# A change to a kernel

A Trainium2 kernel in raw Bass. Each change is traced through the code before it is run; then its result is given, and at the end why.

## The inputs

From the reference program:

~~~python
D_MODEL = 1024
BATCH = 1
SEQ = 2048
DEPTH = 1
D_MIX = D_MODEL
POOL_WINDOWS = (2, 4, 8, 16)
N_POOL_GROUPS = len(POOL_WINDOWS)
POOL_WIDTH = D_MIX // 4
POOL_GROUP = POOL_WIDTH // N_POOL_GROUPS
DIFF_WIDTH = D_MIX // 2
DIFF_HEAD_DIM = 64
DIFF_HEADS = DIFF_WIDTH // (2 * DIFF_HEAD_DIM)
SB_WIDTH = D_MIX - POOL_WIDTH - DIFF_WIDTH
SB_HEAD_DIM = 64
SB_HEADS = SB_WIDTH // SB_HEAD_DIM
D_IN = POOL_WIDTH + 3 * DIFF_WIDTH + 3 * SB_WIDTH
D_FF = -(-(8 * D_MODEL) // (3 * 256)) * 256
Q_BLOCK = 128
EPS = 1e-6
_first_inputs = first_inputs
_narrow_inputs = first_inputs
CHUNK = 128
MIX_WIDTH = D_MODEL
GMLP_WIDTH = MIX_WIDTH // 2
GMLP_GROUP_DIM = 128
N_GMLP_GROUPS = GMLP_WIDTH // GMLP_GROUP_DIM
RET_WIDTH = MIX_WIDTH - GMLP_WIDTH
RET_HEAD_DIM = 128
N_RET_HEADS = RET_WIDTH // RET_HEAD_DIM
ROPE_THETA = 10000.0
PROJ_SIZES = [GMLP_WIDTH, GMLP_WIDTH, GMLP_WIDTH, RET_WIDTH, RET_WIDTH, RET_WIDTH, RET_WIDTH]
PROJ_WIDTH = sum(PROJ_SIZES)
def setup_inputs(seed=0):
    out = dict(first_inputs(seed))
    for name, value in second_inputs(seed + 1).items():
        if name != "x":
            out[name + "_2"] = value
    return out
def setup_inputs(seed=0):
    import zlib
    import numpy as np
    out = dict(_drawn_inputs(seed))
    spreads = {}
    factors = {'lam_q1': 8.0, 'g_pre_2': 2.8, 'ret_gn_g_2': 2.67}
    for name, (base, spread) in spreads.items():
        noise = np.random.default_rng([zlib.crc32(name.encode()), seed]).standard_normal(out[name].shape)
        drawn = base * np.exp(spread * noise) if base else spread * noise
        out[name] = __import__('jax').numpy.asarray(drawn.astype(out[name].dtype))
    for name, factor in factors.items():
        out[name] = (out[name] * factor).astype(out[name].dtype)
    return out
~~~

## The kernel

This version passes the check below. Parts that the changes do not touch are left out, as marked.

~~~python
import itertools
import math
from collections import deque
from contextlib import ExitStack
import numpy as np
import concourse.bass as bass
from concourse import mybir
F32 = mybir.dt.float32
FR = mybir.dt.float32r
I32 = mybir.dt.int32
BF = mybir.dt.bfloat16
ACT = mybir.ActivationFunctionType
ALU = mybir.AluOpType
AX = mybir.AxisListType.X
S = 2048
D = 1024
CT = 512
NC = S // CT
# ... lines 19 to 55 left out
    for _ in range(3):
# ... lines 57 to 65 left out
    def inc(self, name, event, by=1):
        if name not in self.sems:
            self.sems[name] = self.ctx.enter_context(self.nc.semaphore(name))
        self.count[name] = self.count.get(name, 0) + by
        self.at[event] = (name, self.count[name])
        return self.sems[name], by
    def landed(self, name, event):
        return self.inc(name, event, 16)
# ... lines 74 to 80 left out
        self.engine, self.sig, self.seen = engine, sig, {}
    def wait_ge(self, *event):
        if isinstance(self.engine, Counting):
            return
        name, value = self.sig.at[event]
        if self.seen.get(name, 0) < value:
            self.engine.wait_ge(self.sig.sems[name], value)
            self.seen[name] = value
class Ring:
    def __init__(self, n, held=()):
        self.held = [()] * n
        self.n = 0
        for i, h in enumerate(held):
            self.held[i] = tuple(h)
    def take(self, *freed):
        i = self.n % len(self.held)
        self.n += 1
        before, self.held[i] = self.held[i], freed
        return i, before
    def skip(self, n):
        self.n += n
    def all_held(self):
        return tuple(e for h in self.held for e in h)
# ... lines 104 to 130 left out
KEPT = 2 * NC * len(blocks_in())
SPLIT = KEPT + 2 * len(blocks_chunk())
# ... lines 133 to 144 left out
def order_of_work():
    steps = []
    do = steps.append
# ... lines 148 to 153 left out
    def rstd(stream, key, n, c0, width, after, src="ss"):
# ... lines 155 to 157 left out
    def projections():
        bank = Ring(4)
# ... lines 160 to 173 left out
        def flush(held=0, kps=range(4)):
# ... lines 175 to 221 left out
        def norm_scale(nm, c, g, engines, after=()):
# ... lines 223 to 232 left out
        def f_block(w, rd, first, done, joint=False, ready=False):
# ... lines 234 to 267 left out
        def t_block(ws, rd, dones, ahead=None, parts=(range(8),), ready=False):
            for g in range(2):
                if g and late:
                    flush(0, (3,) if ready else range(4))
                for w, done in zip(ws, dones):
                    u = unit()
                    b, before = bank.take(done("frees", g, u, None))
                    for v in range(2):
# ... lines 276 to 284 left out
                        last = ahead and g and w == ws[-1]
# ... lines 286 to 349 left out
        for _ in range(2):
# ... lines 351 to 356 left out
        ada = itertools.chain(ada_steps(), gw_steps())
# ... lines 358 to 370 left out
        for c in range(NC):
            rd = ("n1", c)
            late.append(lambda held, kps, c=c, rd=rd, free=big_free[1]: turn_round(rd, 1, scaled("n1", c, 1), "n1", free, None, held, kps))
            for nblk, (kind, c0, idx) in enumerate(blocks_in()):
                w = next_weights((c, nblk) != (0, 0))
                if (c, nblk) == (0, 0):
                    first_norm(1)
                    split_half()
# ... lines 379 to 385 stand in the diff
                    for cost in t_block([w], rd, [done], turn_next(c) if nblk == 9 else None):
                        if nblk >= 1 and (c, nblk) >= (0, 4):
                            next(ada, None)
                        yield cost
                    us = mm["n"] - 2, mm["n"] - 1
                else:
                    def done(what, f, u, b):
                        nonlocal us_all
                        if what == "frees":
                            return ("uc", u) if kind == "u" else ("ql", u)
# ... lines 396 to 453 left out
        for c in range(NC):
# ... lines 455 to 534 left out
            for kind, g in ffn_order():
                if kind == "g":
                    w = next_weights()
                    held = []
# ... lines 539 to 627 left out
            def ret_turn(h, buf):
                def turned():
                    nonlocal ret_after
                    _, before = turns.take(("rq", c, h))
                    _, before2 = keys.take(("rk", c, h))
                    do(("ret_turn", c, h, buf, before + before2, ret_after or small_first))
                    ret_after = (("ro", c, h),)
                return turned
            def ret_steps(h, bufs, toks):
                def scores():
                    _, before = turns.take(("rm", c, h))
                    _, before2 = keys.take(("rst", c, h, 3))
                    do(("ret_scores", c, h, bufs, before + before2, toks[1]))
                def out():
                    _, before = turns.take(("rc", c, h))
                    _, before2 = keys.take(("rc", c, h))
                    do(("ret_out", c, h, bufs, before + before2))
                def gate():
# ... lines 646 to 665 left out
            for nun, (kind, idx, req) in enumerate(units):
                bufs, last, own = [], [], deque()
                count, total = 0, 8 * len(req)
                ends = nun == len(units) - 1
                def taken(i):
# ... lines 671 to 677 left out
                    gate = kind == "g" and i == 2
# ... lines 679 to 743 left out
            def out_taken(i):
                def done(what, tile, u, b):
# ... lines 746 to 751 left out
                    if i and tile % 2:
                        rstd("proj", ("out", c, g), 2, 2 * g, 1024, [("sq", "out", c, s) for s in (2 * g, 2 * g + 1)])
                        for s in (2 * g, 2 * g + 1):
# ... lines 755 to 757 left out
                            if c < NC - 1:
                                stored_out.append(("load_x", "y", c + 1, s, (("fz", c, s),)))
                            after(8 if c < NC - 1 else 0, *stored_out)
# ... lines 761 to 763 left out
            ahead = (lambda kps: turn_round(("y", c + 1), 0, (("y", c + 1, 0),), "y", big_free[0], None, 2, kps)) if c < NC - 1 else None
            yield from t_wide(wide_weights(), rd, out_taken(1), ahead)
            rows_free = (("fy", c, 3),)
# ... lines 767 to 777 stand in the diff
        loaded = {"k": 0, "v": 0, "q": 0}
        released = {"k": [], "v": [], "q": []}
        kslot, vslot, qslot = {}, {}, {}
        order = {"k": (kslot, blocks_kv, 4), "v": (vslot, blocks_kv, 4), "q": (qslot, tiles, 3)}
# ... lines 782 to 813 left out
        def in_halves(n, fn, first=False):
# ... lines 815 to 823 left out
        def scores(c, x, r):
            b, before = sring.take(("ex", x["x"], r) if x["j"] < 4 else ("sz", x["x"], r))
            do(("scores", c, x["x"], r, x["j"], x["qt"], x["kb"], x["w"], kslot[c, x["j"], x["kb"]],
                qslot[c, x["j"], x["qt"]], b, before))
            if r:
                if x["qt"] == 3:
                    released["k"].append(("sc", x["x"], r))
                if x["last"]:
                    released["q"].append(("sc", x["x"], r))
                load_ahead()
# ... lines 834 to 843 stand in the diff
                    load_ahead()
                if x["last"]:
# ... lines 846 to 852 stand in the diff
            j, qt = x["j"], x["qt"]
            do(("fold_out", c, x["x"], r, j, qt, fold_after[qt % 2]))
            fold_after[qt % 2] = (("ot", c, j, qt),)
            def turn_back():
                _, before = tring.take(("o2", c, j, qt))
                do(("turn_out", c, j, qt, before))
                do(("take_turned", c, j, qt, ob_after[j % 2]))
                if qt == 3:
# ... lines 861 to 870 stand in the diff
        m_after = {m: () for m in range(4)}
        for c in range(NC):
            yield "proj", c
# ... lines 874 to 877 left out
            def soft_exp(x, r):
# ... lines 879 to 892 left out
            for j in range(4):
                for qt in range(4):
                    tile = []
                    for kb in range(nc):
                        x = dict(j=j, qt=qt, g=4 * j + qt, kb=kb, w=CT if kb < c else 128 * qt + 128, first=kb == 0,
                                 last=kb == c, x=xid, p=[], b=[])
                        xid += 1
                        m = x["g"] % 4
                        for r in range(2):
# ... lines 902 to 904 left out
                            if r == 0:
                                tile.append(x)
                                if x["last"]:
# ... lines 908 to 910 left out
                                in_halves(2 * lag + 2, lambda x=x: weigh(c, x, 0, 128), True)
                            yield from half(softmax_cost(c, x["w"]) / 2)
            while any(soon):
# ... lines 914 to 919 stand in the diff
            def sb_scan(x, carry):
                x["c"], cbefore = cslot.take(("sz", x["x"], x["r"]))
                do(("sb_scan", x["x"], x["r"], x["w"], x["b"], x["a"], x["c"], cbefore, x["first"],
                    None if x["first"] else (carry["x"], carry["c"])))
            behind = {}
            for j in (4, 5):
                for qt in range(4):
                    for kb in range(nc)[::-1]:
                        for r in range(2):
                            x = dict(j=j, qt=qt, kb=kb, w=CT if kb < c else 128 * qt + 128, first=kb == c, last=kb == 0, x=xid, r=r)
                            x["b"] = scores(c, x, r)
                            sb_logs(x)
                            in_halves(1, lambda x=x, carry=behind.get(r): sb_scan(x, carry))
                            in_halves(3, lambda x=x: do(("sb_weights", x["x"], x["r"], x["w"], x["a"])))
# ... lines 934 to 936 left out
                            for _ in range(2):
                                yield from half(sticks_cost(c, x["w"]) / 2)
                        xid += 1
# ... lines 940 to 945 stand in the diff
    pace = [1.0]
    wants = [None]
    rate = sum(attention_cost(c) for c in range(NC)) / 1940.0
# ... lines 949 to 974 left out
        if start is None and kv_first and 0 in proj_done:
# ... lines 976 to 978 left out
    for _, late_steps in chores:
        steps.extend(late_steps)
    return steps
def build(nc, I, const, out, scr):
    with ExitStack() as ctx:
        def sbt(name, n, dt=F32, stack=ctx):
            return stack.enter_context(nc.sbuf_tensor(name, [128, n], dt))
# ... lines 986 to 989 left out
        with ExitStack() as lay:
            W5 = sbt("W5", 2048, FR, lay)
        RAW = sbt("RAW", 3072)
        CB = sbt("CB", 640)
        ST = sbt("ST", 512)
        GROW = sbt("GROW", 256)
        ROW = sbt("ROW", 1024)
        SM = sbt("SM", 592)
        with ExitStack() as lay:
            KV = sbt("KV", 8192, FR, lay)
# ... lines 1000 to 1005 stand in the diff
            STG = sbt("STG", 4096, FR, lay)
        with ExitStack() as lay:
            AT = sbt("AT", 4096, FR, lay)
        GB = sbt("GB", 4608)
        PS = [ctx.enter_context(nc.psum_tensor(f"PS{i}", [128, 512], F32)) for i in range(8)]
# ... lines 1011 to 1050 left out
        ACC = KVF[:, 4096:7168]
        ADA = [KVF[:, 7168:8192], KVF[:, 2048:3072]]
        ONEM = KVF[:, 3072:3200]
        NU = CT + 16
        pua = [XH[:, NU * f:NU * f + NU] for f in range(2)]
# ... lines 1056 to 1062 stand in the diff
        def ev(i):
            return GB[:, 2048 + 256 * i:2048 + 256 * i + 256]
        gwraw, gwmade = GB[:, 4352:4480], GB[:, 4480:4608]
# ... lines 1066 to 1088 left out
        def stage(s):
            return STG[:, 1024 * s:1024 * s + 512], STG[:, 1024 * s + 512:1024 * s + 1024]
        def keys_of(kb):
            return KV[:, 2048 * kb:2048 * kb + 1024]
        def values_of(kb):
            return KV[:, 2048 * kb + 1024:2048 * kb + 2048]
        def queries(s):
# ... lines 1096 to 1101 stand in the diff
            return PP[:, 3072 + 256 * (qt % 2):3328 + 256 * (qt % 2)]
        def gated(s):
            return XS[:, 512 * s:512 * s + 512]
# ... lines 1105 to 1108 left out
        def outs_of(j):
            return OB[:, 512 * (j % 2):512 * (j % 2) + 512]
# ... lines 1111 to 1124 left out
        inc, landed = sig.inc, sig.landed
        def tensor_program(pe):
# ... lines 1127 to 1162 left out
            def gemm_w(u, w, t, j, b, before, rd):
# ... lines 1164 to 1166 left out
                qh, ql = half_of(2 * w + j)
# ... lines 1168 to 1189 left out
            def turn_x(rd, g, ks, b, before, made, kind, free, evs):
                for e in before + made:
                    on.wait_ge(*e)
                on.wait_ge("first")
# ... lines 1194 to 1212 left out
            def scores(c, x, r, j, qt, kb, w, ks, q, b, before):
                for e in before:
                    on.wait_ge(*e)
                on.wait_ge("k", c, j, kb)
# ... lines 1217 to 1222 left out
            def turn_p(x, r, w, p, made, bbefore):
                on.wait_ge(*made)
                for e in bbefore:
                    on.wait_ge(*e)
                src = probs(p)
# ... lines 1228 to 1250 stand in the diff
                on.wait_ge("th", x, r)
                on.wait_ge("tl", x, r)
                vv = values_of(vs).rearrange("p (t r m) -> p t r m", t=4, r=2)
                pp = turned_both(s)
                o = PS[7][:, 256 * r:256 * r + 256].rearrange("p (a q) -> p a q", a=2)
                for i in range(w // 128):
                    m = pe.matmul(o, vv[:, i, r, :], pp[:, :, 128 * i:128 * i + 128],
                                  start=first and i == 0 and r == 0, stop=last and i == w // 128 - 1, skip_group_check=True)
                m.then_inc(*inc("weighed", ("pv", x, r)))
            def turn_out(c, j, qt, before):
                on.wait_ge("of", c, j, qt)
# ... lines 1262 to 1266 left out
            def ada_cols(b, before):
                for e in before:
                    on.wait_ge(*e)
                for n in range(2):
                    on.wait_ge("ada", 7, n)
# ... lines 1272 to 1275 left out
            def ada_rows(bb):
                on.wait_ge("ada", 7, 2)
# ... lines 1278 to 1336 left out
        def scalar_program(act):
# ... lines 1338 to 1344 left out
            def split_w(n, slot_free):
# ... lines 1346 to 1348 left out
                act.activation(half_of(n)[0], rawp(n), ACT.Copy).then_inc(*inc("w_hi", ("w_hi", n)))
            def square(nm, c, t, src, to, col, after):
                for e in after:
                    on.wait_ge(*e)
                dst = junk if to == "junk" else xs[:, t, :]
# ... lines 1354 to 1381 left out
            def turn_x(rd, g, ks, b, before, made, kind, free, evs):
                for e in free:
                    on.wait_ge(*e)
                for i, k in enumerate(ks):
                    hi = bigh[:, k, 256 * g:256 * g + 256]
# ... lines 1387 to 1390 left out
                    else:
# ... lines 1392 to 1394 left out
                        else:
                            on.wait_ge("first")
# ... lines 1397 to 1400 left out
                            m = act.activation(hi, src, ACT.Identity, scale=scale_col(kind, k))
                    m.then_inc(*inc("x_hi", ("xh", rd, g, k)))
            def store_qk(c, u, kind, b, s, sbefore, ft):
                on.wait_ge("mm", u)
                for e in sbefore:
                    on.wait_ge(*e)
                act.activation(stage(s)[0], PS[b][:, :], ACT.Identity,
                               scale=0.125 if kind == "q" else 1.0).then_inc(*inc("qkv_hi", ("qh", u)))
            def store_v(c, u, b, s, sbefore, ft, g):
# ... lines 1410 to 1416 stand in the diff
            def put_qk(c, u, kind, s, ft):
                on.wait_ge("qh", u)
                on.wait_ge("ql", u)
                for a, src in enumerate(stage(s)):
                    for r in range(2):
                        rows = src[64 * r:64 * r + 64, :].bitcast(F32)
                        if kind == "q":
                            act.dma_start(QS[ft, 4 * c:4 * c + 4, :, a, r, :].rearrange("q d t -> d q t"),
                                          rows.rearrange("d (q t) -> d q t", q=4)).then_inc(*landed(f"s_st{s}", ("qst", u)))
                        else:
# ... lines 1427 to 1440 stand in the diff
            def soft_exp(x, r, m, kb, w, b, s, before, m_after):
                nm, sm, _ = norm_cols(m, 4 * r + kb, 1)
                on.wait_ge("mx", x, r)
# ... lines 1444 to 1446 left out
            def soft_factors(c, g, m, nk, x):
# ... lines 1448 to 1451 left out
                                   bias=SC2[:, 4 * m + r:4 * m + r + 1]).then_inc(*inc("p_factor", ("gf", c, g, r)))
            def split_p(x, r, w, s, sbefore):
                on.wait_ge("tp", x, r)
# ... lines 1455 to 1460 stand in the diff
                for e in before:
                    on.wait_ge(*e)
                act.activation(a, PS[4 + b][:, 0:w], ACT.Abs).then_inc(*inc("sb_log", ("sab", x, r)))
# ... lines 1464 to 1467 left out
            def sb_weights(x, r, w, a_):
# ... lines 1469 to 1471 left out
            def head_square(c, j, made, used):
                n = 4 if j < 4 else 8
                en = 512 // n
# ... lines 1475 to 1484 left out
            def gate(c, held, s, before):
# ... lines 1486 to 1491 left out
            def up(c, u, b, s, f, gu, a, at_free):
                on.wait_ge("up", u)
                for e in at_free:
                    on.wait_ge(*e)
                act.activation(at[a][:, 0, f, :], gated(s), ACT.Copy).then_inc(*inc("act_hi", ("ah", u)))
            def ada(g, n, na):
# ... lines 1498 to 1507 left out
            def take_p(u, b, buf, g, after):
# ... lines 1509 to 1511 left out
                act.activation(pbv(buf)[:, 2 * g:2 * g + 2, :], two(b), ACT.Copy).then_inc(*inc("p_taken", ("pc", u)))
# ... lines 1513 to 1524 left out
            def ret_turn(c, h, B, before, read):
# ... lines 1526 to 1528 left out
                act.activation(qT, PS[2][:, :], ACT.Copy).then_inc(*inc("ret_qk", ("rq", c, h)))
                act.activation(kT, PS[3][:, :], ACT.Copy).then_inc(*inc("ret_qk", ("rk", c, h)))
            def take_o(c, u, b, t, n0, after):
                on.wait_ge("mm", u)
                for e in after:
                    on.wait_ge(*e)
# ... lines 1535 to 1541 stand in the diff
                    mine[kind](*a)
        def vector_program(dve):
            on = Waits(dve, sig)
            def start():
                dve.memset(ONE, 1.0).then_inc(*inc("lam_step", ("one",)))
            def constants():
# ... lines 1548 to 1550 left out
                dve.reduce_sum(LAME[:, 0:1], LAMV[:, 0:64], AX).then_inc(*inc("lam_step", ("lam1",)))
# ... lines 1552 to 1555 left out
                dve.reduce_sum(LAME[:, 1:2], LAMV[:, 0:64], AX).then_inc(*inc("lam_step", ("lam2",)))
# ... lines 1557 to 1562 left out
            def rstd(key, n, c0, width, after, src, used):
# ... lines 1564 to 1567 left out
                dve.tensor_scalar(v, s, 1.0 / width, EPS, ALU.mult, ALU.add).then_inc(*inc("norm_step", ("var",) + key))
# ... lines 1569 to 1573 left out
                dve.tensor_scalar(t, t, -0.5, 1.5, ALU.mult, ALU.add).then_inc(*inc("norm_step", ("y3",) + key))
# ... lines 1575 to 1589 left out
            def rstd_pair(c, g, used):
# ... lines 1591 to 1596 left out
                dve.tensor_scalar(v1, s1, 1.0 / 1024, EPS, ALU.mult, ALU.add).then_inc(*inc("norm_step", ("v1",) + key))
                dve.tensor_scalar(tv, s2, 1.0 / 1024, None, ALU.mult).then_inc(*inc("norm_step", ("v2",) + key))
                on.wait_ge("v2", *key)
                dve.scalar_tensor_tensor(v2, v1, EPS, tv, ALU.mult, ALU.add).then_inc(*inc("norm_step", ("var",) + key))
# ... lines 1601 to 1605 left out
                dve.tensor_scalar(t_, t_, -0.5, 1.5, ALU.mult, ALU.add).then_inc(*inc("norm_step", ("y3",) + key))
# ... lines 1607 to 1616 left out
            def turn_x(rd, g, ks, b, before, made, kind, free, evs):
                los = [bigl[:, k, 256 * g:256 * g + 256] for k in ks]
                his = [bigh[:, k, 256 * g:256 * g + 256].bitcast(F32) for k in ks]
                if kind == "pre":
                    on.wait_ge("xp", rd, g, ks[-1])
                    on.wait_ge("mod")
                    for i, k in enumerate(ks):
                        for e in evs[i][1]:
                            on.wait_ge(*e)
                        dve.tensor_scalar(ev(evs[i][0]), PS[b][:, 256 * i:256 * i + 256], GPC[:, k:k + 1], SHC[:, k:k + 1], ALU.mult,
                                          ALU.add).then_inc(*inc("x_out", ("xe", rd, g, k)))
# ... lines 1628 to 1639 left out
            def store_u(c, u, b, s, sbefore, f):
                on.wait_ge("mm", u)
                for e in sbefore:
                    on.wait_ge(*e)
                dve.tensor_copy(stage(s)[0].bitcast(F32), PS[b][:, :]).then_inc(*inc("u_out", ("uc", u)))
            def store_qk(c, u, kind, b, s, sbefore, ft):
                hi, lo = stage(s)
                on.wait_ge("qh", u)
# ... lines 1648 to 1653 stand in the diff
            def pool_load(c, u_stored, free):
                for e in free:
                    on.wait_ge(*e)
                dve.memset(pw, 0.0).then_inc(*inc("pool_step", ("pwz", c)))
            def pool_sums(c, f):
# ... lines 1659 to 1664 left out
                    while w < hi_w:
                        dst, s0 = pbuf[(n + 1) % 2], 2 * w - 1
                        if n:
                            on.wait_ge("ps", c, f, n, 0)
                        dve.tensor_tensor(dst[:, s0:NU], src[:, s0:NU], src[:, s0 - w:NU - w],
                                          ALU.add).then_inc(*inc("pool_step", ("ps", c, f, n + 1, 0)))
# ... lines 1671 to 1673 left out
                        for part, at_w in enumerate((lo_w, hi_w)):
                            if w == at_w:
                                on.wait_ge("ps", c, f, n, 0)
                                rows = slice(64 * part, 64 * part + 64)
                                dve.tensor_copy(pl[rows, :], dst[rows, 16:NU]).then_inc(*inc("pool_step", ("pc", c, f, part)))
# ... lines 1679 to 1687 left out
            def pool_mix(c, f, b, before):
                on.wait_ge("pm", c, f)
                dve.tensor_copy(pua[f][:, 0:CT], PS[b][:, :]).then_inc(*inc("pool_out", ("po", c, f)))
            def soft_max(x, r, m, kb, w, b, last, m_after):
                on.wait_ge("sc", x, r)
                nm, _, _ = norm_cols(m, 4 * r + kb, 1)
# ... lines 1694 to 1699 left out
                dve.tensor_reduce(nm, PS[4 + b][:, 0:w], AX, ALU.max, negate=True).then_inc(*inc("row_max", ("mx", x, r)))
            def soft_factors(c, g, m, nk, x):
# ... lines 1702 to 1704 left out
                dve.tensor_reduce(sc[:, 0:2], nm, AX, ALU.min).then_inc(*inc("soft_step", ("gm", c, g)))
            def soft_finish(c, g, m, nk):
# ... lines 1707 to 1711 left out
                dve.reduce_sum(sc[:, 2:4], sm, AX).then_inc(*inc("soft_step", ("g2", c, g)))
# ... lines 1713 to 1718 left out
            def combine(x, c, g, m, kb, w, p):
                q = 8 * m + kb + 4
                on.wait_ge("pw", x)
                on.wait_ge("g5", c, g)
                dve.scalar_tensor_tensor(probs(p[0])[:, 0:w], probs(p[1])[:, 0:w], MX[:, q:q + 1], probs(p[0])[:, 0:w], ALU.mult,
                                         ALU.add).then_inc(*inc("combined", ("cmb", x)))
            def split_p(x, r, w, s, sbefore):
# ... lines 1726 to 1738 stand in the diff
                on.wait_ge("pv", x, r)
                for e in before:
                    on.wait_ge(*e)
                dve.tensor_reduce(dst, src.rearrange("p r a q -> p r q a"), AX, ALU.add).then_inc(*inc("o_step", ("of", c, j, qt)))
            def take_turned(c, j, qt, O_before):
                dst = outs_of(j)[:, 128 * qt:128 * qt + 128].rearrange("p (r e) -> p r e", r=2)
                src = PS[6][:, 0:256].rearrange("p (r a e) -> p r a e", r=2, a=2)
                on.wait_ge("ot", c, j, qt)
                for e in O_before:
                    on.wait_ge(*e)
                dve.tensor_reduce(dst, src.rearrange("p r a e -> p r e a"), AX, ALU.add).then_inc(*inc("o_step", ("o2", c, j, qt)))
            def sb_scan(x, r, w, b, a_, cs, cbefore, first, carry):
# ... lines 1751 to 1753 left out
                dve.scalar_tensor_tensor(a, z, 0.0, a, ALU.max, ALU.add).then_inc(*inc("sb_step", ("sp", x, r)))
# ... lines 1755 to 1767 left out
                dve.tensor_tensor_scan(o[:, ::-1], ONE.broadcast_to([128, w]), a[:, ::-1], init, ALU.mult,
                                       ALU.add).then_inc(*inc("sb_step", ("ss", x, r)))
# ... lines 1770 to 1776 left out
            def add_out(c, u, b, t, n0):
                on.wait_ge("mm", u)
                on.wait_ge("x", "y", c, t)
                dst = xh[:, t, n0:n0 + 512]
                dve.tensor_tensor(dst, PS[b][:, :], dst, ALU.add).then_inc(*inc("residual", ("res", u)))
            def up(c, u, b, s, f, gu, a, at_free):
                on.wait_ge("mm", u)
                on.wait_ge("sg", gu)
                dve.tensor_tensor(gated(s), PS[b][:, :], gated(s), ALU.mult).then_inc(*inc("upped", ("up", u)))
# ... lines 1786 to 1790 left out
            def ada(g, n, na):
# ... lines 1792 to 1794 left out
                if g == 0:
                    dve.tensor_scalar(acc, a, CC[:, 0:1], None, ALU.mult).then_inc(*inc("ada_step", ("ada", g, n)))
                else:
                    on.wait_ge("ada", g - 1, n)
                    dve.scalar_tensor_tensor(acc, a, CC[:, g:g + 1], acc, ALU.mult, ALU.add).then_inc(*inc("ada_step", ("ada", g, n)))
            def ada_cols(b, before):
# ... lines 1801 to 1803 left out
                dve.tensor_tensor(SHC, SHC, MODC[:, 0:8], ALU.add).then_inc(*inc("ada_step", ("shc",)))
                dve.tensor_tensor(SCC, SCC, MODC[:, 8:16], ALU.add).then_inc(*inc("ada_step", ("scc0",)))
# ... lines 1806 to 1965 left out
        def gpsimd_program(pool):
            on = Waits(pool, sig)
            def split_w(n, slot_free):
                on.wait_ge("w_hi", n)
                for i in range(2):
                    hi, lo = [a[:, 512 * i:512 * i + 512] for a in half_of(n)]
                    pool.tensor_tensor(lo, rawp(n)[:, 512 * i:512 * i + 512], hi.bitcast(F32),
                                       ALU.subtract).then_inc(*inc("w_lo", ("w_lo", n, i)))
            def turn_x(rd, g, ks, b, before, made, kind, free, evs):
# ... lines 1975 to 1977 left out
                hi, lo = bigh[:, k, 256 * g:256 * g + 256], bigl[:, k, 256 * g:256 * g + 256]
# ... lines 1979 to 1991 left out
            def up(c, u, b, s, f, gu, a, at_free):
                hi, lo = at[a][:, 0, f, :], at[a][:, 1, f, :]
# ... lines 1994 to 2004 left out
        def sync_program(sp):
# ... lines 2006 to 2008 left out
            def constants_first(i):
                if i:
                    sp.dma_start(G1C, col(I["norm1_g"][0, :]), allow_slow_non_contiguous=True).then_inc(*landed("s_first", ("first",)))
                else:
                    sp.dma_start(CB[:, :], const[:, 0:640]).then_inc(*landed("s_first", ("first",)))
# ... lines 2014 to 2025 left out
            def constants():
# ... lines 2027 to 2030 left out
                for f in range(2):
                    sp.dma_start(US[f, :, 0:16], GB[:, 4096:4112]).then_inc(*landed("s_us", ("zero", f)))
# ... lines 2033 to 2052 left out
            def keep_w(n):
                on.wait_ge("w_lo", n, 1)
                s = half_place(n)
                sp.dma_start(WS[n - KEPT, :, :], place_of(n).bitcast(F32)).then_inc(*landed(f"s_keep{s}", ("kept", n)))
            def fetch_w(n, after):
                for e in after:
                    on.wait_ge(*e)
                first = KEPT + (n - KEPT) % (SPLIT - KEPT)
                on.wait_ge("kept", first)
                s = half_place(n)
                sp.dma_start(place_of(n).bitcast(F32), WS[first - KEPT, :, :]).then_inc(
                    *landed(f"s_fetch{s}", ("fetched", n)))
            def pool_load(c, u_stored, free):
# ... lines 2066 to 2072 left out
                for f in range(2):
                    sp.dma_start(pua[f], US[f, :, CT * c:CT * c + NU]).then_inc(*landed("s_u", ("ul", c, f)))
                sig.at["pwl", c] = sig.at["ul", c, 1]
            def pool_store(c):
                for f in range(2):
                    on.wait_ge("po", c, f)
                    sp.dma_start(ys_v[:, 4 * c:4 * c + 4, 128 * f:128 * f + 128],
                                 pua[f][:, 0:CT].rearrange("p (t e) -> p t e", t=4)).then_inc(*landed("s_us", ("pst", c)))
            def load_k(c, j, kb, s, after):
                for e in after:
                    on.wait_ge(*e)
                sp.dma_start(keys_of(s).bitcast(F32), KS[j, kb, :, :, :].rearrange("p r t -> p (r t)")).then_inc(
                    *landed(f"s_k{s}", ("k", c, j, kb)))
# ... lines 2086 to 2093 stand in the diff
                for d in range(2):
                    sp.dma_start(queries(s)[64 * d:64 * d + 64, :].bitcast(F32),
                                 QS[j, 4 * c + qt, :, :, :, :].rearrange("d a r t -> d (a r t)")).then_inc(
                                     *landed(f"s_q{s}", ("q", c, j, qt)))
            def store_head(c, j):
                on.wait_ge("fm", c, j)
                sp.dma_start(ys_v[:, 4 * c:4 * c + 4, 256 + 128 * j:384 + 128 * j],
                             outs_of(j).rearrange("p (t e) -> p t e", t=4)).then_inc(*landed(f"s_o{j % 2}", ("yst", c, j)))
# ... lines 2102 to 2106 left out
            def load_ada(g, n, na):
                if na >= 2:
                    on.wait_ge("ada", (na - 2) // 3, (na - 2) % 3)
# ... lines 2110 to 2114 left out
            def ada_rows(bb):
                on.wait_ge("gp", 1)
                sp.dma_start(GP[0:1, :], ROW[0:1, :]).then_inc(*landed("s_gp", ("gps",)))
# ... lines 2118 to 2122 left out
            def load_tables(c, after):
# ... lines 2124 to 2130 left out
                sp.dma_start(GB[:, 4096:4608], GWS[:, :, :].rearrange("p g t -> p (g t)")).then_inc(*landed("s_r2", ("r2l", c)))
# ... lines 2132 to 2135 left out
            def store_tables():
                on.wait_ge("cs")
                for i, a in enumerate((cos_all, sin_all)):
                    sp.dma_start(TB[i, :, :], a).then_inc(*landed("s_tab", ("tables",)))
# ... lines 2140 to 2143 left out
            def make_gw(g, b, before):
                on.wait_ge("gwm", g)
                sp.dma_start(GWS[:, g, :], gwmade).then_inc(*landed("s_gws", ("gws", g)))
# ... lines 2147 to 2180 left out
        def _(e):
            tensor_program(e)
        @block.scalar
        def _(e):
            scalar_program(e)
        @block.vector
        def _(e):
            vector_program(e)
        @block.gpsimd
        def _(e):
            gpsimd_program(e)
        @block.sync
        def _(e):
# ... lines 2194 to 2197 left out
def kernel(**inputs):
# ... lines 2199 to 2202 left out
    for name in _INS:
        a = np.ascontiguousarray(inputs[name])
        arrays[f"in_{name}"] = a
        aps[name] = nc.dram_tensor(f"in_{name}", a.shape, mybir.dt.from_np(a.dtype), kind="ExternalInput").ap()
    arrays["shape_constants"] = shape_constants()
# ... lines 2208 to 2214 stand in the diff
    r = run_bass_kernel_spmd(nc, [arrays], core_ids=[0])
    return r.results[0]["out_0"]
~~~

## The check

Each version is built for the chip and then run in the instruction-level simulator with its race detector on. The run must end, and the outputs must be finite and agree with the reference within bounds. A version can fail by a data race, a semaphore race, a deadlock, NaN or inf, wrong values, a read of memory that it has not written, or a refusal by the build. The simulator fills memory that was never written with NaN and refuses most reads of bytes that still belong to an earlier tile.

## Change 1, to the kernel above

~~~diff
--- before.py
+++ after.py
@@ -379,7 +379,7 @@
                 if kind == "v":
                     def done(what, g, u, b):
                         if what == "frees":
-                            return ("ql", u)
+                            return ("ql" if idx == 2 else "qh", u)
                         s, before = staged.take(("qst", u))
                         do(("store_v", c, u, b, s, before, 2 * idx, g))
                         put_later(("put_v", c, u, s, 2 * idx, g))
@@ -767,11 +767,12 @@
             pace[0] = 1.0
             gb_free = tuple(("out", c, t) for t in range(4)) + (("sq", "out", c, 3),)
     def attention():
-        sring, tring, oring = Ring(2), Ring(1), Ring(1)
+        sring, tring, oring = Ring(2), Ring(1), Ring(4)
         pch = Ring(10, [(("tables",),)] * 10)
-        pt = Ring(2)
+        pt = Ring(4)
         ob_after = [(), ()]
         fold_after = [(), ()]
+        in_bank = {}
         heads = [(c, j) for c in range(NC) for j in range(6)]
         tiles = [(c, j, qt) for c, j in heads for qt in range(4)]
         blocks_kv = [(c, j, kb) for c, j in heads for kb in (range(c + 1) if j < 4 else range(c, -1, -1))]
@@ -834,10 +835,11 @@
             return b
         def weigh(c, x, r, en):
             o_before = ()
+            j, qt = x["j"], x["qt"]
             if x["first"] and r == 0:
-                _, o_before = oring.take(("o2" if en == 128 else "of", c, x["j"], x["qt"]))
-            do(("pv" if en == 128 else "pv_sb", c, x["x"], r, x["j"], x["qt"], x["kb"], x["w"], x["s"], vslot[c, x["j"], x["kb"]], en, x["first"],
-                x["last"], o_before))
+                in_bank[j, qt], o_before = oring.take(("o2" if en == 128 else "of", c, j, qt))
+            do(("pv" if en == 128 else "pv_sb", c, x["x"], r, j, qt, x["kb"], x["w"], x["s"], vslot[c, j, x["kb"]], in_bank[j, qt],
+                x["first"], x["last"], o_before))
             if r == 128 // en - 1:
                 if x["qt"] == 3:
                     released["v"].append(("pv", x["x"], r))
@@ -846,7 +848,7 @@
                     take = take_out if en == 128 else fold_out
                     (take(c, x, r, en) if c == 0 else in_halves(1, lambda: take(c, x, r, en), True))
         def take_out(c, x, r, en):
-            do(("take_out", c, x["x"], r, x["j"], x["qt"], en, ob_after[x["j"] % 2]))
+            do(("take_out", c, x["x"], r, x["j"], x["qt"], in_bank[x["j"], x["qt"]], ob_after[x["j"] % 2]))
             if x["qt"] == 3:
                 in_halves(1, lambda: finish_head(c, x["j"]))
         def fold_out(c, x, r, en):
@@ -861,10 +863,10 @@
                     in_halves(1, lambda: finish_head(c, j))
             in_halves(FB, turn_back)
         def turn(x, r, src, made):
-            b, bbefore = tring.take(("tl", x["x"], r))
+            b, bbefore = tring.take(("tl", x["x"], r) if x["j"] > 3 else ("tw", x["x"]))
             x["s"], sbefore = pt.take(("pv", x["x"], r))
             do(("turn_p", x["x"], r, x["w"], src, made, bbefore))
-            do(("split_p", x["x"], r, x["w"], x["s"], sbefore))
+            do(("split_p" if x["j"] > 3 else "keep_p", x["x"], r, x["w"], x["s"], sbefore))
         yield "proj", 0
         load_ahead()
         yield 8.0
@@ -914,6 +916,8 @@
                 yield from half(0.8)
             aslot, cslot = Ring(6, pch.held[:6]), Ring(3, pch.held[7:])
             fold_after[0] = fold_after[1] = pch.held[6]
+            pt = Ring(2, [pt.held[2 * i] + pt.held[2 * i + 1] for i in range(2)])
+            oring = Ring(1, [oring.all_held()])
             def sb_logs(x):
                 x["a"], before = aslot.take(("tp", x["x"], x["r"]))
                 do(("sb_logs", x["x"], x["r"], x["w"], x["b"], x["a"], before))
@@ -940,6 +944,8 @@
             while any(soon):
                 yield from half(0.8)
             pch = Ring(10, aslot.held + [fold_after[0] + fold_after[1]] + cslot.held)
+            pt = Ring(4, [pt.held[i // 2] for i in range(4)])
+            oring = Ring(4, oring.held * 4)
             att_done.add(c)
     proj, att = projections(), attention()
     spent = {"proj": 0.0, "att": 0.0, "paced": 0.0}
@@ -1000,6 +1006,8 @@
         KVF = sbt("KVF", 8192)
         QQ = sbt("QQ", 1536, FR)
         PP = sbt("PP", 5120)
+        with ExitStack() as lay:
+            PTW = sbt("PTW", 2048, F32, lay)
         PT = sbt("PT", 2048, FR)
         OB = sbt("OB", 1024)
         with ExitStack() as lay:
@@ -1056,7 +1064,7 @@
         pbuf = [XH[:, NU * (2 + f):NU * (3 + f)] for f in range(2)]
         pls = [XH[:, 4 * NU + CT * f:4 * NU + CT * f + CT] for f in range(2)]
         pw = XH[:, 4096 - 256:4096]
-        QS, KS, VS, US, YS, GP, GWS, WS, TB = [scr[n] for n in ("QS", "KS", "VS", "US", "YS", "GP", "GWS", "WS", "TB")]
+        QS, KS, VS, VW, US, YS, GP, GWS, WS, TB = [scr[n] for n in ("QS", "KS", "VS", "VW", "US", "YS", "GP", "GWS", "WS", "TB")]
         x_v = I["x"][0, :, :].rearrange("(t p) d -> p t d", p=128)
         o_v = out[0, :, :].rearrange("(t p) d -> p t d", p=128)
         ys_v = YS.rearrange("(t p) d -> p t d", p=128)
@@ -1096,6 +1104,10 @@
             return QQ[:, 512 * s:512 * s + 512]
         def turned(s):
             return PT[:, 1024 * s:1024 * s + 512], PT[:, 1024 * s + 512:1024 * s + 1024]
+        def whole(s):
+            return PTW[:, 512 * s:512 * s + 512]
+        def whole_values_of(kb):
+            return KVF[:, 2048 * kb + 1024:2048 * kb + 1536]
         def turned_both(s):
             return PT[:, 1024 * s:1024 * s + 1024].rearrange("p (a t) -> p a t", a=2)
         def folded(qt):
@@ -1228,23 +1240,17 @@
                 for i in range(w // 128):
                     m = pe.transpose(PS[6][:, 128 * i:128 * i + 128], src[:, 128 * i:128 * i + 128], ident)
                 m.then_inc(*inc("p_turned", ("tp", x, r)))
-            def pv(c, x, r, j, qt, kb, w, s, vs, en, first, last, o_before):
+            def pv(c, x, r, j, qt, kb, w, s, vs, ob, first, last, o_before):
                 on.wait_ge("v", c, j, kb)
                 for e in o_before:
                     on.wait_ge(*e)
-                on.wait_ge("th", x, r)
-                on.wait_ge("tl", x, r)
-                vv = values_of(vs).rearrange("p (t a e) -> p t a e", t=4, a=2)
-                hi, lo = turned(s)
-                e0 = en * r
-                o = PS[7][:, 128 * r:128 * r + 2 * en]
+                on.wait_ge("tw", x)
+                vv = whole_values_of(vs).rearrange("p (t e) -> p t e", t=4)
                 for i in range(w // 128):
-                    pe.matmul(o, hi[:, 128 * i:128 * i + 128], vv[:, i, :, e0:e0 + en], start=first and i == 0 and r == 0,
-                              stop=False, skip_group_check=True)
-                    m = pe.matmul(o[:, 0:en], lo[:, 128 * i:128 * i + 128], vv[:, i, 0, e0:e0 + en], start=False,
+                    m = pe.matmul(PS[7][:, 128 * ob:128 * ob + 128], whole(s)[:, 128 * i:128 * i + 128], vv[:, i, :], start=first and i == 0,
                                   stop=last and i == w // 128 - 1, skip_group_check=True)
                 m.then_inc(*inc("weighed", ("pv", x, r)))
-            def pv_sb(c, x, r, j, qt, kb, w, s, vs, en, first, last, o_before):
+            def pv_sb(c, x, r, j, qt, kb, w, s, vs, ob, first, last, o_before):
                 on.wait_ge("v", c, j, kb)
                 for e in o_before:
                     on.wait_ge(*e)
@@ -1410,7 +1416,8 @@
                 on.wait_ge("mm", u)
                 for e in sbefore:
                     on.wait_ge(*e)
-                act.activation(stage(s)[0], PS[b][:, :], ACT.Copy).then_inc(*inc("qkv_hi", ("qh", u)))
+                to = stage(s)[0] if ft == 4 else stage(s)[0].bitcast(F32)
+                act.activation(to, PS[b][:, :], ACT.Copy).then_inc(*inc("qkv_hi", ("qh", u)))
             def put_u(c, u, s, f):
                 on.wait_ge("uc", u)
                 act.dma_start(US[f, :, 16 + CT * c:16 + CT * c + CT], stage(s)[0].bitcast(F32)).then_inc(*landed(f"s_st{s}", ("ust", u)))
@@ -1427,14 +1434,16 @@
                             act.dma_start(KS[ft, c, 64 * a:64 * a + 64, r, :], rows).then_inc(*landed(f"s_st{s}", ("qst", u)))
             def put_v(c, u, s, ft, g):
                 on.wait_ge("qh", u)
+                if ft < 4:
+                    for f in range(2):
+                        view = stage(s)[0].rearrange("p (u n) -> p u n", u=2)[:, :, 128 * f:128 * f + 128]
+                        act.dma_start(VW[ft + f, c, :, 2 * g:2 * g + 2, :], view.bitcast(F32)).then_inc(*landed(f"s_st{s}", ("qst", u)))
+                    return
                 on.wait_ge("ql", u)
                 for a, src in enumerate(stage(s)):
                     for f in range(2):
                         view = src.rearrange("p (u n) -> p u n", u=2)[:, :, 128 * f:128 * f + 128]
-                        if ft < 4:
-                            act.dma_start(VS[ft + f, c, :, 2 * g:2 * g + 2, a, :], view.bitcast(F32)).then_inc(*landed(f"s_st{s}", ("qst", u)))
-                            continue
-                        by_head = VS[ft + f, c, :, :, :, :].rearrange("p t a e -> p (t a e)").rearrange("p (t r a e) -> p t r a e", t=4, r=2, a=2)
+                        by_head = VS[f, c, :, :, :, :].rearrange("p t a e -> p (t a e)").rearrange("p (t r a e) -> p t r a e", t=4, r=2, a=2)
                         for i in range(2):
                             act.dma_start(by_head[:, 2 * g + i, :, a, :],
                                           view[:, i, :].rearrange("p (r e) -> p r e", r=2).bitcast(F32)).then_inc(*landed(f"s_st{s}", ("qst", u)))
@@ -1455,6 +1464,11 @@
                 for e in sbefore:
                     on.wait_ge(*e)
                 act.activation(turned(s)[0][:, 0:w], PS[6][:, 0:w], ACT.Copy).then_inc(*inc("p_hi", ("th", x, r)))
+            def keep_p(x, r, w, s, sbefore):
+                on.wait_ge("tp", x, r)
+                for e in sbefore:
+                    on.wait_ge(*e)
+                act.activation(whole(s)[:, 0:w], PS[6][:, 0:w], ACT.Copy).then_inc(*inc("p_hi", ("tw", x)))
             def sb_logs(x, r, w, b, a_, before):
                 a = probs(a_)[:, 0:w]
                 on.wait_ge("sc", x, r)
@@ -1535,7 +1549,7 @@
                 act.activation(og[:, t, n0:n0 + 512], PS[b][:, :], ACT.Copy).then_inc(*inc("o_taken", ("oc", u)))
             mine = dict(start=start, constants=constants, split_w=split_w, square=square, rstd=rstd, rstd_pair=rstd_pair, scale=scale,
                         turn_x=turn_x, store_qk=store_qk, store_v=store_v, put_u=put_u, put_qk=put_qk, put_v=put_v,
-                        soft_exp=soft_exp, soft_factors=soft_factors, split_p=split_p, sb_logs=sb_logs, sb_weights=sb_weights, head_square=head_square, gate=gate, up=up, ada=ada,
+                        soft_exp=soft_exp, soft_factors=soft_factors, split_p=split_p, keep_p=keep_p, sb_logs=sb_logs, sb_weights=sb_weights, head_square=head_square, gate=gate, up=up, ada=ada,
                         rotary_tables=rotary_tables, take_p=take_p, take_g=take_g, ret_gate=ret_gate, ret_turn=ret_turn, take_o=take_o)
             for kind, *a in steps:
                 if kind in mine:
@@ -1648,6 +1662,8 @@
                 dve.scalar_tensor_tensor(lo, PS[b][:, :], 0.125 if kind == "q" else 1.0, hi.bitcast(F32), ALU.mult,
                                          ALU.subtract).then_inc(*inc("qkv_lo", ("ql", u)))
             def store_v(c, u, b, s, sbefore, ft, g):
+                if ft < 4:
+                    return
                 hi, lo = stage(s)
                 on.wait_ge("qh", u)
                 dve.tensor_tensor(lo, PS[b][:, :], hi.bitcast(F32), ALU.subtract).then_inc(*inc("qkv_lo", ("ql", u)))
@@ -1726,13 +1742,12 @@
                 hi, lo = [a[:, 0:w] for a in turned(s)]
                 on.wait_ge("th", x, r)
                 dve.tensor_tensor(lo, PS[6][:, 0:w], hi.bitcast(F32), ALU.subtract).then_inc(*inc("p_lo", ("tl", x, r)))
-            def take_out(c, x, r, j, qt, en, O_before):
-                dst = outs_of(j)[:, 128 * qt:128 * qt + 128]
-                src = PS[7][:, 0:256].rearrange("p (a e) -> p e a", a=2)
+            def take_out(c, x, r, j, qt, ob, O_before):
                 on.wait_ge("pv", x, r)
                 for e in O_before:
                     on.wait_ge(*e)
-                dve.tensor_reduce(dst, src, AX, ALU.add).then_inc(*inc("o_step", ("o2", c, j, qt)))
+                dve.tensor_copy(outs_of(j)[:, 128 * qt:128 * qt + 128],
+                                PS[7][:, 128 * ob:128 * ob + 128]).then_inc(*inc("o_step", ("o2", c, j, qt)))
             def fold_out(c, x, r, j, qt, before):
                 dst = folded(qt).rearrange("p (r q) -> p r q", r=2)
                 src = PS[7][:, :].rearrange("p (r a q) -> p r a q", r=2, a=2)
@@ -2086,8 +2101,11 @@
             def load_v(c, j, kb, s, after):
                 for e in after:
                     on.wait_ge(*e)
-                sp.dma_start(values_of(s).bitcast(F32), VS[j, kb, :, :, :, :].rearrange("p t a e -> p (t a e)")).then_inc(
-                    *landed(f"s_v{s}", ("v", c, j, kb)))
+                if j < 4:
+                    sp.dma_start(whole_values_of(s), VW[j, kb, :, :, :].rearrange("p t e -> p (t e)")).then_inc(*landed(f"s_v{s}", ("v", c, j, kb)))
+                else:
+                    sp.dma_start(values_of(s).bitcast(F32), VS[j - 4, kb, :, :, :, :].rearrange("p t a e -> p (t a e)")).then_inc(
+                        *landed(f"s_v{s}", ("v", c, j, kb)))
             def load_q(c, j, qt, s, after):
                 for e in after:
                     on.wait_ge(*e)
@@ -2208,7 +2226,7 @@
     const = nc.dram_tensor("shape_constants", [128, C_END], F32, kind="ExternalInput").ap()
     out = nc.dram_tensor("out_0", [1, S, D], F32, kind="ExternalOutput").ap()
     scr = {}
-    for name, shape in (("QS", [6, 16, 64, 2, 2, 128]), ("KS", [6, NC, 128, 2, CT]), ("VS", [6, NC, 128, 4, 2, 128]),
+    for name, shape in (("QS", [6, 16, 64, 2, 2, 128]), ("KS", [6, NC, 128, 2, CT]), ("VS", [2, NC, 128, 4, 2, 128]), ("VW", [4, NC, 128, 4, 128]),
                         ("US", [2, 128, S + 16]), ("YS", [S, D]), ("GP", [1, D]), ("GWS", [128, 4, 128]), ("WS", [SPLIT - KEPT, 128, 2048]), ("TB", [2, 128, 1024])):
         scr[name] = nc.dram_tensor("scratch_" + name, shape, F32, kind="Internal").ap()
     build(nc, aps, const, out, scr)
~~~

### Trace

1. The hunks, in order.
- `done` for kind "v": a projection bank is freed by "qh" unless `idx == 2`.
- `oring` and `pt` become `Ring(4)`; `in_bank` is new.
- `weigh`: records `in_bank[j, qt]` and passes it in place of `en`.
- `take_out` step carries the slot `ob`.
- `turn`: for j < 4, `tring` is freed by ("tw", x) and the step is `keep_p`.
- Before the sticks phase `pt` folds to 2 slots and `oring` to 1; after it both unfold to 4.
- `PTW` (2048 F32) is laid over `PT`; `whole`, `whole_values_of`, and the scratch `VW` are new.
- `pv`: one fp32 matmul per 128 keys into `PS[7][:, 128 * ob:128 * ob + 128]`.
- ScalarE `store_v`, `put_v`, `keep_p`; VectorE `store_v` returns for `ft < 4`; `take_out` becomes a `tensor_copy` from `PS[7]`.
- `load_v` reads `VW` for j < 4 and `VS[j - 4]` otherwise; `VS` shrinks to 2 heads.

2. The v path. idx 0 and 1 give ft 0 and 2, and idx 2 gives ft 4. For ft < 4, VectorE returns, so "ql" is never recorded for those units. The bank's free event is then "qh", raised by the only remaining reader, the ScalarE copy, and `put_v` returns before `on.wait_ge("ql", u)`. For ft = 4 the old path stands. ScalarE waits on its own "qh" before the DMA, which orders the staged bytes.

3. DRAM shapes. `VW[ft + f, c, :, 2 * g:2 * g + 2, :]` is [128, 2, 128] and matches `view`. Heads 0 to 3 and t 0 to 3 are all covered over ft, f and g. `load_v` reads 512 words into `KVF[:, 2048 * kb + 1024:2048 * kb + 1536]`; slot 3 ends at 7680, inside 8192. `VS[f, ...]` is written for f = 0, 1 and read as `VS[j - 4]` for j = 4, 5. The number of `landed` increments per unit drops from 4 to 2, and `sig.at` records the final count, so waits on "qst" follow it. The waits that order `load_v` after the stores are left out.

4. Aliasing. `PTW` is released before `PT` is allocated, the pattern used for `KV` and `KVF`, so no space is added. `whole(s)` for s = 0..3 spans columns 0 to 2047. `turned(s)` slot i covers whole slots 2i and 2i+1, and the fold `pt.held[2 * i] + pt.held[2 * i + 1]` matches that. The unfold `pt.held[i // 2]` is its inverse. `whole(s)[:, 0:w]` is written by `keep_p` before `pv` reads it, through "tw". Both matmul operands are F32 in SBUF, written as F32, and the output is 128 columns of PSUM, which is legal.

5. `PS[6]`. `keep_p` waits on ("tp", x, r), and the next `turn_p` waits on ("tw", x) through `tring`. For j < 4 `weigh` is called only with r = 0, so the key without r is unique provided `turn` is also called once per x; that call is left out. With ScalarE as the only reader, this bank is ordered.

6. `oring` by hand, c = 0. Before the change, `Ring(1)` made the first `pv` of each tile wait on "o2" of the tile just before it. After it:
- (j 0, qt 0): slot 0, before `()`.
- (0, 1): slot 1, before `()`.
- (0, 2): slot 2, before `()`.
- (0, 3): slot 3, before `()`.
- (1, 0): slot 0, before ("o2", 0, 0, 0).
- Last, (3, 3): slot 3, before ("o2", 0, 2, 3).
For c ≥ 1 the first four takes wait only on the last sticks "of". No tile waits on its predecessor's "o2" any more.

7. Written-bits. Each tile's first matmul has `start=True`, which clears the bits of the whole bank and leaves the data. `weigh` steps follow tile order (kb inside qt), and matmuls complete in program order, so tile n's group ends before tile n+1's starts. The finished columns keep their values for the later copy, and no sum is broken.

8. Can tile n+1's matmul write `PS[7]` while VectorE copies tile n out? The copy of (0, 0) reads columns 0 to 127, all partitions, after ("pv", x0, 0) and `O_before`, and raises ("o2", 0, 0, 0). The `pv` of (0, 1) writes columns 128 to 255 of the same bank, all partitions. Its waits are ("v", 0, 0, 0), an empty `o_before`, and ("tw", x1). The Trainium skill, "PSUM — Partial Sum Buffer", states that two engines on one bank and quadrant at once collide even at disjoint columns, raise an error, and give the reader wrong data; the guard must be by bank, not address.

9. Does a chain through ("tw", x1) close it? "tw" needs ("tp", x1) and `sbefore`, which is empty for x1. `turn_p` of x1 needs ("cmb", x1) from VectorE and ("tw", x0). Through ("cmb", x1) the chain closes only if the `take_out` step of tile n stands in VectorE's program before `combine` of the first block of tile n+1. For c = 0, `take` is issued at once inside `weigh`, which is delayed by `2 * lag + 2` halves. Tile n+1 begins two halves later, so its `combine` comes after that `take_out` only if it is scheduled less than two halves ahead of its own `weigh`. The chain of `combine`, `turn` and `weigh` would have to fit there; the lines giving those delays and `lag` are left out. For c ≥ 1, `take` is delayed one more half by `in_halves(1, ...)`, leaving about one half between it and the next `weigh`. The code is a lagged pipeline, and `pt` with several slots exists so that `turn` runs ahead of `weigh`. In the printed lines nothing orders the copy before the next write.

10. The reverse order. The copy of tile n waits only on ("pv", xn) and on `ob_after`, which concerns `OB`; it does not wait on ("pv", xn+1). Neither direction is ordered by a printed wait.

11. The phase changes. `Ring(1, [oring.all_held()])` makes the first `pv_sb` wait on the last four "o2" events, so the whole-bank use is guarded. `oring.held * 4` makes slots 0 to 3 wait on the last "of". `fold_out` is unchanged. All waited events are raised by earlier steps, so no cycle appears.

12. Weighing. The v path, the aliasing, the rings of `pt` and the written-bits hold. The one fault is the removed wait between the VectorE copy out of `PS[7]` and the next tile's matmul into other columns of that bank. It can arise at the first tiles of c = 0, and there are 15 such pairs per chunk. The byte ranges are disjoint, so values may survive some schedules, but the accesses are unordered on one bank. The forecast is a PSUM bank conflict reported as a data race.

Verdict before the run: it fails with a data race (chance of passing: 14 in 100).

### Result

The version failed with a data race.

~~~text
PsumBankConflict: PSUM bank conflict (core 0): PE WRITE(PS7) and the earlier DVE READ(PS7) both use PSUM bank 7, partitions 0-31, and nothing orders them: the earlier instruction is DVE instruction #265 and engine PE is only synchronized with DVE instructions through #261.
Prior Instruction I-31884 : DVE TensorCopy wait:S[weighed]>=1 out=[dt.float32@OB_set:[[1024, 128], [1, 128]]] in=[dt.float32@PS7_set:[[512, 128], [1, 128]]]  update:S[o_step]++1
Current Instruction I-1979 :  PE Matmult wait:S[p_hi]>=2 out=[dt.float32@PS7_set+128:[[512, 128], [1, 128]]] in=[dt.float32@KVF_set+1024:[[8192, 128], [1, 128]], dt.float32@PTW_set+512:[[2048, 128], [1, 128]]] start_tensor_calc=True stop_tensor_calc=False tile_size=(128, 128) tile_position=(0, 0) 
~~~

## Trying a fix

Step 8 found this. DVE #265 is the `tensor_copy` of tile (0, 0); PE, synchronized only through #261, writes `PS7_set+128` for tile (0, 1), with `PTW_set+512` as slot 1. `Ring(4)` dropped the predecessor's "o2" wait; one shared bank needs one ring slot, in every chunk.

~~~diff
--- before.py
+++ after.py
@@ -768,5 +768,5 @@
             gb_free = tuple(("out", c, t) for t in range(4)) + (("sq", "out", c, 3),)
     def attention():
-        sring, tring, oring = Ring(2), Ring(1), Ring(4)
+        sring, tring, oring = Ring(2), Ring(1), Ring(1)
         pch = Ring(10, [(("tables",),)] * 10)
         pt = Ring(4)
@@ -946,5 +946,4 @@
             pch = Ring(10, aslot.held + [fold_after[0] + fold_after[1]] + cslot.held)
             pt = Ring(4, [pt.held[i // 2] for i in range(4)])
-            oring = Ring(4, oring.held * 4)
             att_done.add(c)
     proj, att = projections(), attention()
~~~

Each tile's first `pv` now waits on the previous tile's "o2", so copy and next write alternate on bank 7; `in_bank` stays 0 and the sticks phase inherits the last event. The step order is that of the passing kernel, which had this wait, so a deadlock is unlikely. The four `pt` slots and the fp32 path stay. The remaining risk is a later fault hidden by the first, in the `VW` stores or the `PTW` aliasing. Chance of passing: 87 in 100.

The patched version passed the check.

The patched version passed: the tile loop and both phase changes run with one `oring` slot. It cures the fault with a real "o2" wait and gives up the four rotating slots, so `in_bank` is always 0. "one shared bank needs one ring slot" is too strong: four slots with a wait on the predecessor's "o2" would also order the pair (not run). Dropping the unfold line was not tested alone, and the patched version was not run on a chip.

## Why change 1 failed

The rule comes from the Trainium skill, "PSUM — Partial Sum Buffer": two engines on one bank and quadrant collide even at disjoint columns, so the guard must go by bank and quadrant (by bank is the simple form), not by columns. `Ring(1)` protected these lines before the change.

On a chip (not run), an overlap would, by that page, raise `PSUM_COLLISION` with status 1004 and mostly give the copy wrong data.

The trace in hindsight. The forecast was right, and steps 6 and 8 decided it. Step 9 rested on left-out delays and left open whether the "tw" chain closes the gap; the message settles that it does not for the reported pair. Steps 3 and 5 rested on left-out lines, and step 4 inferred the `PTW` overlay from the `KV`/`KVF` pattern; the patched version leaves those lines as they were and passes, which clears them for the simulator only.

To carry over. When a ring over a PSUM accumulator is widened so that its slots are column ranges of one bank, list the waits of the next slot's first matmul and check that one of them follows the other engine's read of the previous slot. Disjoint columns in one bank and quadrant give no protection.
